# A change to a kernel

A Trainium2 kernel in Tile. Each change is traced through the code before it is run; then its result is given, and at the end why.

## The inputs

From the reference program:

~~~python
D_MODEL = 2048
BATCH = 1
SEQ = 256
DEPTH = 1
CHUNK = 64
N_META = 16
EPS = 1e-5
ALPHA = (2 * DEPTH) ** 0.25
BETA = (8 * DEPTH) ** -0.25
MIX_WIDTH = D_MODEL
MIX_A = MIX_WIDTH // 2
MIX_B = MIX_WIDTH - MIX_A
A_HEAD_DIM = 128
A_HEADS = MIX_A // A_HEAD_DIM
A_KV_RANK = 256
IDX_HEADS = 16
IDX_DIM = 64
TOPK_MAX = 256
Q_BLOCK = 128
REL_BUCKETS = 32
REL_MAX_DIST = 128
G_HEADS = 4
G_VAL_DIM = MIX_B // G_HEADS
G_KEY_DIM = G_VAL_DIM // 2
G_GATE_RANK = 16
G_GATE_NORM = 16.0
P_HEADS = 8
P_NKEYS = 128
P_NEXPERTS = P_NKEYS * P_NKEYS
P_QDIM = 256
P_TOPK = 16
P_BLOCK = 256
SPLITS = (A_HEADS * A_HEAD_DIM,
          A_KV_RANK,
          IDX_HEADS * IDX_DIM,
          IDX_DIM,
          IDX_HEADS,
          G_HEADS * G_KEY_DIM,
          G_HEADS * G_KEY_DIM,
          G_HEADS * G_VAL_DIM,
          G_GATE_RANK,
          G_HEADS * G_VAL_DIM)
IN_COLS = sum(SPLITS)
kernel_name = 'hybrid_dsa_gla_peer_stream_encoder'
_drawn_inputs = setup_inputs
def setup_inputs(seed: int = 0) -> dict:
    key = jax.random.key(seed)
    ks = jax.random.split(key, 20)
    f32 = jnp.float32
    def nrm(k, shape, scale):
        return jax.random.normal(k, shape, f32) * scale
    return {
        'x': nrm(ks[0], (BATCH, SEQ, D_MODEL), 1.0),
        'meta_tokens': nrm(ks[1], (N_META, D_MODEL), 1.0),
        'ln0_g': 1.0 + nrm(ks[2], (D_MODEL,), 0.02),
        'ln0_b': nrm(ks[3], (D_MODEL,), 0.02),
        'rel_bias': nrm(ks[4], (REL_BUCKETS, A_HEADS), 0.5),
        'w_in': nrm(ks[5], (DEPTH, D_MODEL, IN_COLS), D_MODEL ** -0.5),
        'w_uk': nrm(ks[6], (DEPTH, A_HEADS, A_KV_RANK, A_HEAD_DIM), A_HEAD_DIM ** -0.5),
        'w_uv': nrm(ks[7], (DEPTH, A_HEADS, A_KV_RANK, A_HEAD_DIM), A_KV_RANK ** -0.5),
        'w_gk2': nrm(ks[8], (DEPTH, G_GATE_RANK, G_HEADS * G_KEY_DIM), G_GATE_RANK ** -0.5),
        'b_gk': nrm(ks[9], (DEPTH, G_HEADS * G_KEY_DIM), 0.1),
        'gla_norm_g': 1.0 + nrm(ks[10], (DEPTH, G_VAL_DIM), 0.02),
        'w_out': nrm(ks[11], (DEPTH, MIX_WIDTH, D_MODEL), BETA * MIX_WIDTH ** -0.5),
        'ln1_g': 1.0 + nrm(ks[12], (DEPTH, D_MODEL), 0.02),
        'ln1_b': nrm(ks[13], (DEPTH, D_MODEL), 0.02),
        'w_pq': nrm(ks[14], (DEPTH, D_MODEL, P_HEADS * P_QDIM), D_MODEL ** -0.5),
        'sub_keys': nrm(ks[15], (DEPTH, P_HEADS, 2, P_NKEYS, P_QDIM // 2), (P_QDIM // 2) ** -0.5),
        'u_tab': nrm(ks[16], (DEPTH, P_NEXPERTS, D_MODEL), D_MODEL ** -0.5),
        'v_tab': nrm(ks[17], (DEPTH, P_NEXPERTS, D_MODEL), BETA * P_HEADS ** -0.5),
        'ln2_g': 1.0 + nrm(ks[18], (DEPTH, D_MODEL), 0.02),
        'ln2_b': nrm(ks[19], (DEPTH, D_MODEL), 0.02),
    }
def setup_inputs(seed=0):
    import zlib
    import numpy as np
    out = dict(_drawn_inputs(seed))
    spreads = {}
    factors = {'b_gk': 4.405, 'gla_norm_g': 19.332, 'ln2_g': 22.971, 'ln2_b': 23.523, 'rel_bias': 4.792}
    for name, (base, spread) in spreads.items():
        noise = np.random.default_rng([zlib.crc32(name.encode()), seed]).standard_normal(out[name].shape)
        drawn = base * np.exp(spread * noise) if base else spread * noise
        out[name] = __import__('jax').numpy.asarray(drawn.astype(out[name].dtype))
    for name, factor in factors.items():
        out[name] = (out[name] * factor).astype(out[name].dtype)
    return out
~~~

## The kernel

This version passes the check below. Parts that the changes do not touch are left out, as marked.

~~~python
from collections import deque
from contextlib import ExitStack, nullcontext
import numpy as np
import concourse.bass as bass
import concourse.tile as tile
from concourse import mybir
from concourse._compat import with_exitstack
F32 = mybir.dt.float32
F32R = mybir.dt.float32r
F16 = mybir.dt.float16
BF16 = mybir.dt.bfloat16
U8 = mybir.dt.uint8
U32 = mybir.dt.uint32
AF = mybir.ActivationFunctionType
ALU = mybir.AluOpType
AX = mybir.AxisListType
P = 128
D = 2048
KT = 16
NM = 16
S = 256
L = NM + S
EPS = 1e-5
ALPHA = 2.0 ** 0.25
NEG = -3.0e38
TOPK = 64
KTILES = ((0, 16), (16, 144), (144, 272))
XM = 4 * NM
GW = 4 * L
BLOCKS = (24, 24, 16, 24, 24, 16)
AHEAD = 3
STARTS = tuple(sum(BLOCKS[:i]) for i in range(len(BLOCKS)))
POOL_PART = 1024
NPOOL, GAP, GAP2 = 2, 7, 7
NACT, WARM = 3, 4
@with_exitstack
def hybrid_layer(ctx: ExitStack, tc: tile.TileContext, a: dict):
# ... lines 38 to 40 left out
    const = ctx.enter_context(tc.tile_pool(name="const", bufs=1))
    st = ctx.enter_context(tc.tile_pool(name="st", bufs=1))
    g = ctx.enter_context(tc.tile_pool(name="g", bufs=1))
    sm = ctx.enter_context(tc.tile_pool(name="sm", bufs=2))
    psp = ctx.enter_context(tc.tile_pool(name="psp", bufs=8, space=bass.MemoryType.PSUM))
    dram = ctx.enter_context(tc.tile_pool(name="dram", bufs=1, space=bass.MemoryType.DRAM))
    def psum():
        return psp.tile([P, 512], F32, name="ps")
    def tmp():
        return sm.tile([P, L], F32, name="tmp", bufs=6)
# ... lines 51 to 54 left out
    def add(gen, gap=1, alone=False):
        queue.append((gen, gap, alone))
# ... lines 57 to 60 left out
    def advance(u):
        with ExitStack() as es:
            for n, ins in ((behind[0], subs), (abehind[0], acts)):
                if n and len(ins) >= n:
                    es.enter_context(tc.issue_after(ins[-n].ins))
            next(u)
# ... lines 67 to 82 left out
    def drain():
        while queue or active:
            step()
# ... lines 86 to 88 left out
    def load(src):
        raw = st.tile([P, D], F32, name="raw", bufs=3)
        nc.sync.dma_start(out=raw, in_=src)
        return raw
    homes = {}
    def load_split(src):
        return split(load(src), homes.pop(id(src), None))
    def split(raw, home=None):
        order = tc.keep_in_program_order if pinned[0] else lambda ins: ins
        if home is None:
            wh = st.tile([P, D], F32R, name="wh", bufs=2)
            wl = st.tile([P, D], F32R, name="wl", bufs=2)
# ... lines 101 to 103 left out
        H = D // 2
        acts.append(order(nc.scalar.copy(out=wh[:, :H], in_=raw[:, :H])))
# ... lines 106 to 110 left out
        def rest():
            acts.append(nc.scalar.copy(out=wh[:, H:], in_=raw[:, H:]))
            if cut > H:
                subs.append(order(nc.vector.tensor_tensor(out=wl[:, H:cut], in0=raw[:, H:cut], in1=wh[:, H:cut].bitcast(F32), op=ALU.subtract)))
            if cut < D:
                lo = max(cut, H)
                nc.gpsimd.tensor_tensor(out=wl[:, lo:], in0=raw[:, lo:], in1=wh[:, lo:].bitcast(F32), op=ALU.subtract)
# ... lines 118 to 121 left out
    def tick(i=0):
        if i == 1:
            while rests:
                rests.pop()()
        step()
    def run(tiles, after=()):
        srcs = [t[0] for t in tiles] + list(after)
        for i, (src, use) in enumerate(tiles):
            w = ahead.pop() if ahead else load_split(src)
            while rests:
                rests.pop()()
            if i + 1 < len(srcs):
                ahead.append(load_split(srcs[i + 1]))
            use(*w)
    def mm3(out, wh, wl, ah, al, first, last):
        nc.tensor.matmul(out, wh, ah, start=first, stop=False)
        nc.tensor.matmul(out, wh, al, start=False, stop=False)
        nc.tensor.matmul(out, wl, ah, start=False, stop=last)
    def project(wh, wl, hT, lo, hi):
        ps = psum()[:, :hi - lo]
        for kt in range(KT):
            ks = slice(kt * P, (kt + 1) * P)
            mm3(ps, wh[:, ks], wl[:, ks], hT[:, kt, 0, lo:hi], hT[:, kt, 1, lo:hi], kt == 0, kt == KT - 1)
            if kt % 4 == 3 and kt < KT - 1:
                tick(kt // 4)
        return ps
    def project_wide(wh, wl, hT):
        ps = psum()
# ... lines 150 to 158 left out
        low, out = tmp(), tmp()
        nc.scalar.copy(out=low[:, :S], in_=ps[:, S:])
        nc.vector.tensor_tensor(out=out[:, :S], in0=ps[:, :S], in1=low[:, :S], op=ALU.add)
        return out[:, :S]
    ident = const.tile([P, P], F32, name="ident")
    lnp = const.tile([P, 4, KT], F32, name="lnp")
    def rsqrt_eps(out, v, scale):
        with tc.high_priority(offset=300):
            n, m = out.shape
            w = sm.tile([P, 4, 8], F32, name="rsq")
            vv, vn, r, t = (w[:n, i, :m] for i in range(4))
            k = 2.0 ** 26
            nc.vector.tensor_scalar(out=vv, in0=v, scalar1=scale * k, scalar2=EPS * k, op0=ALU.mult, op1=ALU.add)
            nc.vector.tensor_scalar(out=vn, in0=v, scalar1=-scale * k, scalar2=-EPS * k, op0=ALU.mult, op1=ALU.add)
            nc.vector.tensor_scalar(out=r.bitcast(U32), in0=vv.bitcast(U32), scalar1=-0.5, scalar2=float(0x5F3759DF), op0=ALU.mult, op1=ALU.add)
            for it, c in enumerate((3.0, 12.0, 768.0)):
                if m == 1:
                    nc.vector.scalar_tensor_tensor(out=t, in0=r, scalar=vn, in1=r, op0=ALU.mult, op1=ALU.mult)
                else:
                    nc.vector.tensor_tensor(out=t, in0=vn, in1=r, op=ALU.mult)
                    nc.vector.tensor_tensor(out=t, in0=t, in1=r, op=ALU.mult)
                nc.vector.scalar_tensor_tensor(out=out if it == 2 else r, in0=t, scalar=c, in1=r, op0=ALU.add, op1=ALU.mult)
    def stats(stt, xt, n, i):
        nc.vector.bn_stats(out=stt[:n, i], in_=xt[:n, i * 512:(i + 1) * 512])
    def normalize(xt, m, r):
        for c in range(4):
            xc = xt[:, c * 512:(c + 1) * 512]
            ins = nc.vector.tensor_scalar(out=xc, in0=xc, scalar1=m, scalar2=r, op0=ALU.subtract, op1=ALU.mult)
        subs.append(ins)
    def to_split(ps_ap, kt, gi, hT, lo):
        full = tmp()[:, :S]
        nc.scalar.activation(out=full, in_=ps_ap, func=AF.Identity, scale=lnp[:, gi, kt:kt + 1], bias=lnp[:, gi + 1, kt:kt + 1])
        nc.vector.tensor_copy(out=hT[:, kt, 0, lo:lo + S], in_=full)
        (nc.gpsimd if kt in (5, 7, 9, 11, 13, 15) else nc.vector).tensor_tensor(out=hT[:, kt, 1, lo:lo + S], in0=full, in1=hT[:, kt, 0, lo:lo + S].bitcast(F32), op=ALU.subtract)
    mem = g.tile([P, 24064], F32, name="mem")
    arena = mem[:, :7424]
    off = [7424]
    def take(*shape):
        n = int(np.prod(shape))
        v = mem[:, off[0]:off[0] + n]
        off[0] += n
        if len(shape) == 2:
            v = v.rearrange("p (a b) -> p a b", b=shape[1])
        if len(shape) == 3:
            v = v.rearrange("p (a b c) -> p a b c", b=shape[1], c=shape[2])
        return v
    ws = [arena[:, i * GW:(i + 1) * GW] for i in range(6)]
    band = arena[:, :2176].rearrange("p (h k) -> p h k", h=8)
    kT = arena[:, 2176:4352].rearrange("p (h k) -> p h k", h=8)
    vA = arena[:, 4352:].rearrange("p (i c) -> p i c", i=3)
    misc, ikT, iw = take(L), take(L), take(2, 16)
    iqT, ckvT, aqT, yB = take(8, S), take(2, L), take(8, S), take(8, S)
    yA = aqT
    o = aqT.rearrange("p (t h) v -> p t h v", t=2)
    gkT, vG, gqT, b, kd = take(GW), take(3, 1024), take(4, S), take(GW), take(3, 512)
    AT = [take(4, P) for t in range(2)]
    rst = take(GW // 2).bitcast(BF16)
    wu2 = mem[:, off[0] - 9376:off[0] - 9376 + 2 * D]
    wu = [mem[:, off[0] - 9376 + D * i:off[0] - 9376 + D * (i + 1)] for i in range(2)]
    bx = b[:, XM:]
    gqx = gqT.rearrange("p h s -> p (h s)")
    gkx = gkT[:, XM:]
    def gview(tl):
        return tl[:, :XM].rearrange("p (h m) -> p h m", h=4), tl[:, XM:].rearrange("p (h s) -> p h s", h=4)
    def cview(ap, w):
        return ap.rearrange("p (c m) -> p c m", m=w)
    w_in = a["w_in"]
    xm, junk = arena[:NM, 4096:6144], mem[:NM, 12800:14848]
    xs = [arena[:, t * D:(t + 1) * D] for t in range(2)]
    mT = arena[:, 6144:6400].rearrange("p (k t) -> p k t", k=KT)
    nc.sync.dma_start(out=xm, in_=a["meta_tokens"])
    for t in range(2):
        for c in range(2):
            cs = slice(c * D // 2, (c + 1) * D // 2)
            nc.sync.dma_start(out=xs[t][:, cs], in_=a["x"][t * P:(t + 1) * P, cs])
    for dst, src in ((ident, "c_ident"), (mT, "m_t"), (lnp, "lnp")):
        nc.sync.dma_start(out=dst, in_=a[src])
    nc.gpsimd.memset(rst, 1.0)
    nc.gpsimd.memset(cview(rst[:, :XM], NM)[:, :, 0:1], 0.0)
    nc.gpsimd.memset(cview(rst[:, XM:], 64)[:, :, 0:1], 0.0)
    for t in range(2):
        nc.gpsimd.memset(AT[t], 0.0)
    negI = const.tile([P, P], BF16, name="negI")
    flip = const.tile([P, P], F32, name="flip")
    wgk = mem[:, 8512:9024]
    glp = const.tile([P, 6], F32, name="glp")
    lev = const.tile([P, 7, P], U8, name="lev")
    levf = mem[:, 11264:12160]
    nc.gpsimd.dma_start(out=wgk[64:80], in_=a["w_gk2"])
    nc.gpsimd.dma_start(out=glp, in_=a["gla_p"])
    pool_part[0] = D
    w0 = st.tile([P, D], F32, name="raw", bufs=3)
    for c in range(2):
        cs = slice(c * D // 2, (c + 1) * D // 2)
        nc.sync.dma_start(out=w0[:, cs], in_=w_in[0][:, cs])
    mvs = const.tile([P, 2, 3], F32, name="mvs")
    nc.gpsimd.memset(mvs, 1.0)
    part = sm.tile([P, 4], F32, name="part")
    nc.scalar.activation(out=junk, in_=xm, func=AF.Identity, accum_out=part[:NM, 0:1])
    nc.scalar.mul(out=part[:NM, 1:2], in_=part[:NM, 0:1], mul=-1.0 / D)
    nc.scalar.mul(out=mvs[:NM, 0, 1:2], in_=part[:NM, 0:1], mul=1.0 / D)
    nc.scalar.activation(out=junk, in_=xm, func=AF.Square, bias=part[:NM, 1:2], accum_out=part[:NM, 2:3])
    nc.scalar.mul(out=mvs[:NM, 1, 1:2], in_=part[:NM, 2:3], mul=1.0 / D)
    hT = g.tile([P, KT, 2, L], F32R, name="actT")
    mst = sm.tile([P, 2, NM], F32, name="mst")
    def rows_to_banks(rows, pss, t, use=None):
        for kt in range(KT):
            ps = pss[kt // 2][:, kt % 2 * S:]
            nc.tensor.transpose(out=ps[:, t * P:(t + 1) * P], in_=rows[:, kt * P:(kt + 1) * P], identity=ident)
            if use and kt % 2:
                for k in (kt - 1, kt):
                    to_split(pss[kt // 2][:, k % 2 * S:k % 2 * S + S], k, *use)
    pss = [psum() for _ in range(8)]
    for t in range(2):
        stt = sm.tile([P, 4, 6], F32, name="bnst")
        for c in range(4):
            stats(stt, xs[t], P, c)
        m, r = mvs[:, 0, 2 * t:2 * t + 1], mvs[:, 1, 2 * t:2 * t + 1]
        nc.vector.bn_aggr(out=mvs[:, :, 2 * t], in_=stt)
        if t == 0:
            rsqrt_eps(mvs[:, 1, 1:2], mvs[:, 1, 1:2], 1.0)
            rsqrt_eps(r, r, 1.0)
            for _ in range(WARM):
                nc.tensor.matmul(pss[0][:24], stt.rearrange("p c k -> p (c k)"), AT[0].rearrange("p h k -> p (h k)"), start=True, stop=True)
            for x in range(2):
                col = arena[:NM, 6400 + P * x:6400 + P * (x + 1)]
                nc.scalar.copy(out=col, in_=mvs[:NM, x, 1:2].broadcast_to([NM, P]))
                nc.tensor.matmul(pss[7][:, P + x * NM:P + (x + 1) * NM], col, ident[:NM, :NM], start=True, stop=True)
            nc.scalar.copy(out=mst, in_=pss[7][:, P:P + 2 * NM].rearrange("p (x t) -> p x t", x=2))
            nc.vector.scalar_tensor_tensor(out=part[:, 3:4], in0=m, scalar=-1.0, in1=r, op0=ALU.mult, op1=ALU.mult)
            for c in range(4):
                xc = xs[t][:, c * 512:(c + 1) * 512]
                if c < NACT:
                    nc.scalar.activation(out=xc, in_=xc, func=AF.Identity, scale=r, bias=part[:, 3:4])
                else:
                    nc.gpsimd.tensor_scalar(out=xc, in0=xc, scalar1=m, scalar2=r, op0=ALU.subtract, op1=ALU.mult)
            ahead.append(split(w0))
            rests.pop()()
        else:
            rsqrt_eps(r, r, 1.0)
            normalize(xs[t], m, r)
        if t == 0:
            rows_to_banks(xs[0], pss, 0)
    for op, v in ((ALU.subtract, mst[:, 0:1]), (ALU.mult, mst[:, 1:2]), (ALU.mult, lnp[:, 0].unsqueeze(2)), (ALU.add, lnp[:, 1].unsqueeze(2))):
        nc.vector.tensor_tensor(out=mT, in0=mT, in1=v.broadcast_to([P, KT, NM]), op=op)
    nc.scalar.copy(out=hT[:, :, 0, :NM], in_=mT)
    nc.vector.tensor_tensor(out=hT[:, :, 1, :NM], in0=mT, in1=hT[:, :, 0, :NM].bitcast(F32), op=ALU.subtract)
    rows_to_banks(xs[1], pss, 1, (0, hT, NM))
    pool_part[0] = 0
    pinned[0] = True
    bvd = dram.tile([8, 400], F32, name="bvd")
    def parameters():
        rb = yB[:32, 0, :8]
        nc.gpsimd.dma_start(out=rb, in_=a["rel_bias"])
        oneh = yB.rearrange("p h s -> p (h s)")[:32, 256:656]
        nc.gpsimd.dma_start(out=oneh, in_=a["c_bucket"])
        nc.gpsimd.dma_start(out=flip, in_=a["c_flip"])
        nc.gpsimd.dma_start(out=levf, in_=a["c_lev"])
        for _ in range(10):
            yield
        nc.scalar.mul(out=negI, in_=ident, mul=-1.0e30)
        ps = psum()
        nc.tensor.matmul(ps[:8, :400], rb, oneh, start=True, stop=True)
        yield
        bv = yB.rearrange("p h s -> p (h s)")[:8, 768:1168]
        nc.vector.tensor_copy(out=bv, in_=ps[:8, :400])
        nc.gpsimd.dma_start(out=bvd, in_=bv)
        nc.gpsimd.tensor_copy(out=lev.rearrange("p l i -> p (l i)"), in_=levf)
    gd = dram.tile([P, P, S], F32, name="gd")
    def zero_fill():
        z = mem[:, 10048:10048 + S]
        nc.gpsimd.memset(z, 0.0)
        rows = gd.rearrange("(n a) p t -> n p a t", a=8)
        for n in range(16):
            nc.sync.dma_start(out=rows[n], in_=z[:, :S].unsqueeze(1).broadcast_to([P, 8, S]))
            for _ in range(6):
                yield
    def use_misc(wh, wl):
        ps = project(wh, wl, hT, 0, L)
        nc.scalar.copy(out=misc, in_=ps)
        nc.vector.tensor_copy(out=ikT[:64], in_=ps[:64])
        nc.gpsimd.dma_start(out=ikT[64:], in_=ikT[:64])
        step()
    def index_weights():
        ps = psum()
        for t in range(2):
            nc.tensor.transpose(out=ps[:, t * 16:(t + 1) * 16], in_=misc[96:112, NM + t * P:NM + (t + 1) * P], identity=ident[96:112, 96:112])
        yield
        nc.vector.tensor_copy(out=iw, in_=ps[:, :32].rearrange("p (t i) -> p t i", t=2))
    def use_gk(h):
        def f(wh, wl):
            ps = project(wh, wl, hT, 0, L)
            m, x = gview(gkT)
            nc.scalar.copy(out=m[:, h], in_=ps[:, :NM])
            nc.scalar.copy(out=x[:, h], in_=ps[:, NM:])
            step()
        return f
    def use_gv(j):
        def f(wh, wl):
            ps = project(wh, wl, hT, 0, L)
            gvT = tmp()
            nc.scalar.copy(out=gvT, in_=ps)
            active.append(turn(j, gvT))
            step()
        return f
    def turn(j, gvT):
        yield
        ps = psum()
        for i, (k0, k1) in enumerate(KTILES):
            nc.tensor.transpose(out=ps[:k1 - k0, i * P:(i + 1) * P], in_=gvT[:, k0:k1], identity=ident)
        yield
        nc.scalar.copy(out=vG[:16, 0, j * P:(j + 1) * P], in_=ps[:16, :P])
        nc.scalar.copy(out=vG[:, 1:, j * P:(j + 1) * P], in_=ps[:, P:3 * P].rearrange("p (i d) -> p i d", i=2))
    def use_copy(dst, lo, scale=1.0):
        def f(wh, wl):
            nc.scalar.mul(out=dst, in_=project(wh, wl, hT, lo, L), mul=scale)
            step()
        return f
    def use_aq(h):
        def f(wh, wl):
            nc.scalar.mul(out=aqT[:, h], in_=project(wh, wl, hT, NM, L), mul=128.0 ** -0.5)
            for t in range(2):
                add(attend(h, t), 2)
            step()
        return f
    def use_go(j):
        def f(wh, wl):
            ps = project(wh, wl, hT, NM, L)
            sl = tmp()
            nc.scalar.activation(out=sl[:, :S], in_=ps, func=AF.Silu)
            nc.vector.tensor_tensor(out=yB[:, j], in0=yB[:, j], in1=sl[:, :S], op=ALU.mult)
            step()
        return f
    el = const.tile([P, 16], F32, name="el")
    def gates():
        zb, e1 = ws[0], ws[1]
        zm, zx = gview(zb)
        pss = []
        for h in range(4):
            ps = psum()
            nc.tensor.matmul(ps[:, :L], wgk[64:80, h * P:(h + 1) * P], misc[64:80], start=True, stop=True)
            pss.append(ps)
        yield
        for h, ps in enumerate(pss):
            nc.vector.tensor_scalar(out=zm[:, h], in0=ps[:, :NM], scalar1=glp[:, h:h + 1], scalar2=None, op0=ALU.add)
            nc.vector.tensor_scalar(out=zx[:, h], in0=ps[:, NM:L], scalar1=glp[:, h:h + 1], scalar2=None, op0=ALU.add)
        yield
        nc.scalar.activation(out=e1, in_=zb, func=AF.Abs)
        yield
        nc.scalar.activation(out=e1, in_=e1, func=AF.Exp, scale=-1.0)
        yield
        nc.scalar.activation(out=e1, in_=e1, func=AF.Ln, bias=1.0)
        yield
        yield
        nc.vector.scalar_tensor_tensor(out=zb, in0=zb, scalar=0.0, in1=e1, op0=ALU.min, op1=ALU.subtract)
        nc.vector.tensor_tensor_scan(out=b, data0=rst, data1=zb, initial=0.0, op0=ALU.mult, op1=ALU.add)
        yield
        e2 = ws[2]
        for lo, n, w in ((0, 4, NM), (XM, 16, 64)):
            v = cview(b[:, lo:lo + n * w], w)
            nc.vector.tensor_tensor(out=cview(e2[:, lo:lo + n * w], w), in0=v, in1=v[:, :, w - 1:w].broadcast_to([P, n, w]), op=ALU.subtract)
        yield
        nc.scalar.activation(out=e2, in_=e2, func=AF.Exp, scale=-1.0 / 16)
        nc.scalar.activation(out=el, in_=cview(bx, 64)[:, :, 63:64].rearrange("p c m -> p (c m)"), func=AF.Exp, scale=1.0 / 16)
    def decayed_keys():
        e2 = ws[2]
        nc.vector.tensor_tensor(out=e2, in0=e2, in1=gkT, op=ALU.mult)
        yield
        e2m, e2x = gview(e2)
        pss = []
        for i in range(3):
            ps = psum()
            n = NM if i == 0 else P
            for h in range(4):
                src = e2m[:, h] if i == 0 else e2x[:, h, (i - 1) * P:i * P]
                nc.tensor.transpose(out=ps[:n, h * P:(h + 1) * P], in_=src, identity=ident)
            pss.append(ps[:n])
        yield
        for i, ps in enumerate(pss):
            nc.scalar.copy(out=kd[:ps.shape[0], i], in_=ps)
    def level(li, s_):
        if s_:
            dd, ql, kl = (ws[3 * ((li + 1) % 2) + q][:, :1024] for q in range(3))
            v = cview(bx, 2 * s_)
            nc.vector.tensor_tensor(out=cview(dd, 2 * s_), in0=v, in1=v[:, :, s_ - 1:s_].broadcast_to([P, 512 // s_, 2 * s_]), op=ALU.subtract)
            yield
            nc.scalar.activation(out=dd, in_=dd, func=AF.Abs)
            yield
            nc.scalar.activation(out=dd, in_=dd, func=AF.Exp, scale=-1.0 / 16)
            yield
            nc.vector.tensor_tensor(out=ql, in0=dd, in1=gqx, op=ALU.mult)
            nc.vector.tensor_tensor(out=kl, in0=dd, in1=gkx, op=ALU.mult)
            yield
            yield
        else:
            ql, kl = gqx, gkx
        pss = []
        for t in range(2):
            ps = psum()
            for h in range(4):
                cs = slice(h * S + t * P, h * S + (t + 1) * P)
                nc.tensor.matmul(ps[:, h * P:(h + 1) * P], kl[:, cs], ql[:, cs], start=True, stop=True)
            pss.append(ps)
        yield
        for t, ps in enumerate(pss):
            nc.vector.copy_predicated(out=AT[t], mask=lev[:, li:li + 1, :].broadcast_to([P, 4, P]), data=ps.rearrange("p (h i) -> p h i", h=4))
    eb = ws[0][:, :1024]
    Sb = [ws[i][:, :1024].rearrange("p (h v) -> p h v", h=4) for i in (1, 2)]
    ss = const.tile([P, 8], F32, name="ss")
    rs = const.tile([P, 8], F32, name="rs")
    def queries_decayed():
        nc.scalar.activation(out=eb, in_=bx, func=AF.Exp, scale=1.0 / 16)
        yield
        nc.vector.tensor_tensor(out=eb, in0=eb, in1=gqx, op=ALU.mult)
    def chunk(c):
        new, old = Sb[c % 2], Sb[(c + 1) % 2]
        ti, r0, r1 = (0, 0, NM) if c == 0 else (1 + (c - 1) // 2, 64 * ((c - 1) % 2), 64 * ((c - 1) % 2) + 64)
        t = c // 2
        pss = []
        for hp in range(2):
            ps = psum()
            for h in (2 * hp, 2 * hp + 1):
                q = (h % 2) * 256
                nc.tensor.matmul(ps[:, q:q + 256], kd[r0:r1, ti, h * P:(h + 1) * P], vG[r0:r1, ti, h * 256:(h + 1) * 256], start=True, stop=True)
                pss.append(ps[:, q:q + 256])
        yield
        for h, ps in enumerate(pss):
            if c == 0:
                nc.vector.tensor_copy(out=new[:, h], in_=ps)
            else:
                nc.vector.scalar_tensor_tensor(out=new[:, h], in0=old[:, h], scalar=el[:, h * 4 + c - 1:h * 4 + c], in1=ps, op0=ALU.mult, op1=ALU.add)
        yield
        rows = slice(64 * (c % 2), 64 * (c % 2) + 64)
        pss = []
        for h in range(4):
            if h % 2 == 0:
                ps = psum()
            po = ps[rows, (h % 2) * 256:(h % 2) * 256 + 256]
            c0 = h * S + c * 64
            nc.tensor.matmul(po, AT[t][:, h, rows], vG[:, 1 + t, h * 256:(h + 1) * 256], start=True, stop=False)
            nc.tensor.matmul(po, eb[:, c0:c0 + 64], new[:, h], start=False, stop=True)
            pss.append(po)
        yield
        for h, po in enumerate(pss):
            nc.scalar.copy(out=o[rows, t, h], in_=po)
            sq = tmp()
            nc.scalar.activation(out=sq[rows, :256], in_=o[rows, t, h], func=AF.Square, accum_out=ss[rows, t * 4 + h:t * 4 + h + 1])
    def out_norm():
        rsqrt_eps(rs, ss, 1.0 / 256)
        yield
        yield
        for t in range(2):
            for h in range(4):
                nc.vector.tensor_scalar(out=o[:, t, h], in0=o[:, t, h], scalar1=rs[:, t * 4 + h:t * 4 + h + 1], scalar2=None, op0=ALU.mult)
            yield
        yield
        yield
    def out_transposed(h):
        pss = []
        for hf in range(2):
            ps = psum()
            for t in range(2):
                nc.tensor.transpose(out=ps[:, t * P:(t + 1) * P], in_=o[:, t, h, hf * P:(hf + 1) * P], identity=ident)
            pss.append(ps)
        yield
        for hf, ps in enumerate(pss):
            nc.scalar.mul(out=yB[:, 2 * h + hf], in_=ps[:, :S], mul=glp[:, 4 + hf:5 + hf])
    rband = arena[:, 4352:6528].rearrange("p (h k) -> p h k", h=8)
    def load_bands():
        bva = bvd[:, :]
        nc.gpsimd.dma_start(out=rband, in_=bass.AP(bva.tensor, bva.offset, [[1, P], [400, 8], [1, L]]))
        nc.gpsimd.dma_start(out=wu[0], in_=a["w_uk"])
        nc.gpsimd.dma_start(out=wu[1], in_=a["w_uv"])
        yield
    def bands(hs):
        pss = []
        for h in hs:
            ps = psum()
            nc.tensor.matmul(ps[:, :L], flip, rband[:, h], start=True, stop=True)
            pss.append(ps)
        yield
        for h, ps in zip(hs, pss):
            nc.scalar.copy(out=band[:, h], in_=ps[:, :L])
    def keys(hs):
        pss = []
        for h in hs:
            ps = psum()
            for r in range(2):
                nc.tensor.matmul(ps[:, :L], wu[0][:, (r * 8 + h) * P:(r * 8 + h + 1) * P], ckvT[:, r], start=r == 0, stop=r == 1)
            pss.append(ps)
        yield
        for h, ps in zip(hs, pss):
            nc.scalar.copy(out=kT[:, h], in_=ps[:, :L])
    def values(i):
        k0, k1 = KTILES[i]
        pss = []
        for c in range(2):
            ps = psum()
            for r in range(2):
                nc.tensor.matmul(ps[:k1 - k0], ckvT[:, r, k0:k1], wu[1][:, r * 1024 + c * 512:r * 1024 + (c + 1) * 512], start=r == 0, stop=r == 1)
            pss.append(ps)
        yield
        for c, ps in enumerate(pss):
            nc.scalar.copy(out=vA[:k1 - k0, i, c * 512:(c + 1) * 512], in_=ps[:k1 - k0])
    score = [sm.tile([P, L], F32, name="acc") for _ in range(2)]
    work = [sm.tile([P, L], F32, name="work") for _ in range(2)]
    nsel = [sm.tile([P, L], BF16, name="nsel") for _ in range(2)]
# ... lines 566 to 568 left out
        pss = []
# ... lines 570 to 576 left out
        for ps in pss:
# ... lines 578 to 586 left out
    def choose(t):
        nk = KTILES[t + 1][1]
        acc, wk = score[t], work[t]
        nc.vector.memset(acc[:64, nk - 64:nk], NEG)
        for i in range(TOPK // 8):
            m8 = sm.tile([P, 8], F32, name="m8")
            src = acc if i == 0 else wk
            nc.vector.max(out=m8, in_=src[:, :nk])
            nc.vector.match_replace(out=wk[:, :nk], in_to_replace=m8, in_values=src[:, :nk], imm_value=-3.2e38)
            if i % 2:
                yield
        nc.vector.tensor_tensor(out=nsel[t][:, :nk], in0=wk[:, :nk], in1=acc[:, :nk], op=ALU.is_equal)
    def attend(h, t):
        nk = KTILES[t + 1][1]
        qs = slice(t * P, (t + 1) * P)
        yield
        ps = psum()
        nc.tensor.matmul(ps[:, :nk], aqT[:, h, qs], kT[:, h, :nk], start=True, stop=False)
        nc.tensor.matmul(ps[:, :nk], negI, nsel[t][:, :nk], start=False, stop=True)
        yield
        lg = tmp()
        mx = sm.tile([P, 4], F32, name="mx", bufs=4)
        nc.vector.tensor_tensor_reduce(out=lg[:, :nk], in0=ps[:, :nk], in1=band[:, h, L - nk:], scale=1.0, scalar=NEG,
                                       op0=ALU.add, op1=ALU.max, accum_out=mx[:, 0:1])
        nc.vector.tensor_scalar(out=mx[:, 1:2], in0=mx[:, 0:1], scalar1=-1.0, scalar2=None, op0=ALU.mult)
        yield
        nc.scalar.activation(out=lg[:, :nk], in_=lg[:, :nk], func=AF.Exp, bias=mx[:, 1:2], accum_out=mx[:, 2:3])
        yield
        nc.vector.reciprocal(out=mx[:, 3:4], in_=mx[:, 2:3])
        nc.vector.tensor_scalar(out=lg[:, :nk], in0=lg[:, :nk], scalar1=mx[:, 3:4], scalar2=None, op0=ALU.mult)
        yield
        yield
        pst = psum()
        for i in range(t + 2):
            k0, k1 = KTILES[i]
            nc.tensor.transpose(out=pst[:k1 - k0, i * P:(i + 1) * P], in_=lg[:, k0:k1], identity=ident)
        yield
        pT = sm.tile([P, 3, P], F32, name="pT")
        nc.scalar.copy(out=pT[:16, 0], in_=pst[:16, :P])
        nc.scalar.copy(out=pT[:, 1:t + 2], in_=pst[:, P:(t + 2) * P].rearrange("p (i q) -> p i q", q=P))
        yield
        ps = psum()
        for i in range(t + 2):
            k0, k1 = KTILES[i]
# ... lines 631 to 634 left out
    def residual():
        xrows = a["x"].rearrange("(t p) d -> t p d", p=P)
        for t in range(2):
            nc.gpsimd.dma_start(out=xr[:, t], in_=xrows[t])
            for _ in range(6):
                yield
            tc.keep_in_program_order(nc.vector.tensor_scalar(out=xr[:, t], in0=xr[:, t], scalar1=mvs[:, 0, 2 * t:2 * t + 1], scalar2=mvs[:, 1, 2 * t:2 * t + 1],
                                                             op0=ALU.subtract, op1=ALU.mult))
        for i, op in ((0, ALU.mult), (1, ALU.add)):
            row = mem[:, 18784 + D * i:18784 + D * (i + 1)]
            nc.gpsimd.dma_start(out=row, in_=a["ln_rows"][i:i + 1, :].broadcast_to([P, D]))
            for _ in range(4):
                yield
            for t in range(2):
                nc.gpsimd.tensor_tensor(out=xr[:, t], in0=xr[:, t], in1=row, op=op)
    w_out = [a["w_out"][c, q] for c in range(4) for q in range(4)]
    run([(w_in[0], use_misc)], [w_in[1]])
    pool_part[0] = 0
    pinned[0] = False
    add(gates())
    beside.append(zero_fill())
    add(index_weights())
    add(parameters())
    run([(w_in[1 + h], use_gk(h)) for h in range(4)], [w_in[5]])
    add(decayed_keys(), 3)
    run([(w_in[5 + h], use_copy(gqT[:, h], NM, 128.0 ** -0.5)) for h in range(4)], [w_in[9]])
    for li, s_ in ((6, 0), (0, 32), (1, 16), (2, 8), (3, 4), (4, 2), (5, 1)):
        add(level(li, s_), 4)
    run([(w_in[9 + j], use_gv(j)) for j in range(8)], [w_in[17]])
    add(queries_decayed(), alone=True)
    for c in range(4):
        add(chunk(c), alone=True)
    add(out_norm(), alone=True)
    for h in range(4):
        add(out_transposed(h), alone=h == 0)
    add(load_bands(), alone=True)
    run([(w_in[17 + j], use_copy(iqT[:, j], NM)) for j in range(8)], [w_in[25]])
    run([(w_in[25 + j], use_copy(ckvT[:, j], 0)) for j in range(2)], [w_in[27]])
    for t in range(2):
        for q in range(4):
            add(index_heads(t, range(4 * q, 4 * q + 4)), 1)
            add((bands, keys)[t](range(2 * q, 2 * q + 2)))
        add(choose(t), alone=True)
    for i in range(3):
        add(values(i))
    run([(w_in[27 + j], use_go(j)) for j in range(8)], [w_in[35]])
    drain()
    beside.append(residual())
    run([(w_in[35 + j], use_aq(j)) for j in range(8)], [w_out[2]])
    yT = hT
    def split_y(src, k0):
        for i in range(4):
            ks, js = slice(k0 + 2 * i, k0 + 2 * i + 2), slice(2 * i, 2 * i + 2)
            nc.scalar.copy(out=yT[:, ks, 0, :S], in_=src[:, js])
            nc.vector.tensor_tensor(out=yT[:, ks, 1, :S], in0=src[:, js], in1=yT[:, ks, 0, :S].bitcast(F32), op=ALU.subtract)
    pm = {}
    st1 = [sm.tile([P, 4, 6], F32, name="bnst") for _ in range(2)]
    QS = (2, 3, 0, 1)
    def use_out(c, q):
        first, last = q == QS[0], q == QS[3]
        def half(t, tiles):
            ts_ = slice(t * P, (t + 1) * P)
            for qq, (wh, wl) in tiles:
                for k in range(4):
                    ks, kt = slice(k * 512, (k + 1) * 512), (4 * qq + k + 8) % KT
                    nc.tensor.matmul(pm[c][t], yT[:, kt, 0, ts_], wh[:, ks], start=qq == QS[0] and k == 0, stop=False)
                    nc.tensor.matmul(pm[c][t], yT[:, kt, 0, ts_], wl[:, ks], start=False, stop=False)
# ... lines 702 to 704 left out
            if last:
                cs = slice(c * 512, (c + 1) * 512)
                nc.vector.scalar_tensor_tensor(out=xr[:, t, cs], in0=xr[:, t, cs], scalar=ALPHA, in1=pm[c][t], op0=ALU.mult, op1=ALU.add)
                stats(st1[t], xr[:, t], P, c)
                if c == 3:
                    mv = sm.tile([P, 2], F32, name="bnmv")
# ... lines 711 to 714 left out
                    else:
                        nb_ = sm.tile([P, 1], F32, name="nb")
                        nc.vector.scalar_tensor_tensor(out=nb_, in0=mv[:, 0:1], scalar=-1.0, in1=mv[:, 1:2], op0=ALU.mult, op1=ALU.mult)
                        for cc in range(4):
                            xc = xr[:, t, cc * 512:(cc + 1) * 512]
                            nc.scalar.activation(out=xc, in_=xc, func=AF.Identity, scale=mv[:, 1:2], bias=nb_)
        def f(*w):
            if first:
                pm[c] = [psum(), psum()]
                if c == 0:
                    split_y(yB, 0)
# ... lines 726 to 740 left out
    hT = g.tile([P, KT, 2, L], F32R, name="actT")
    pss = [psum() for _ in range(8)]
# ... lines 743 to 760 left out
    def top16(v, i, src, n):
        wk = sm.tile([P, 256], F32, name="wk", tag="acc")
        nc.vector.max(out=v[:, :8], in_=src)
        nc.vector.match_replace(out=wk[:, :n], in_to_replace=v[:, :8], in_values=src, imm_value=-3.2e38)
        nc.vector.max(out=v[:, 8:], in_=wk[:, :n])
        nc.vector.max_index(out=i[:, :8], in_max=v[:, :8], in_values=src)
        nc.vector.max_index(out=i[:, 8:], in_max=v[:, 8:], in_values=wk[:, :n])
    qh = {}
    def use_pq(j):
        def f(wh, wl):
            qh[j] = tmp()
            nc.scalar.copy(out=qh[j][:, :S], in_=project(wh, wl, hT, 0, S))
            if j % 2:
                for t in range(2):
                    active.append(scores(j // 2, t))
            step()
        return f
    def scores(h, t):
        yield
        ps = psum()
# ... lines 781 to 784 left out
        nc.scalar.copy(out=sc, in_=ps[:, :256])
# ... lines 786 to 790 left out
    def choose_experts(h, t, sc):
        v16 = sm.tile([P, 2, 16], F32, name="v16")
        hs = slice(h * 16, (h + 1) * 16)
        for c in range(2):
            top16(v16[:, c], ix[:, t, c, hs], sc[:, c * P:(c + 1) * P], P)
            yield
        cand = sm.tile([P, 256], F32, name="cand", tag="work")
        nc.vector.tensor_tensor(out=cand.rearrange("p (a b) -> p a b", a=16), in0=v16[:, 0].unsqueeze(2).broadcast_to([P, 16, 16]),
                                in1=v16[:, 1].unsqueeze(1).broadcast_to([P, 16, 16]), op=ALU.add)
        yield
        top16(tv[:, t, hs], pos[:, t, hs], cand, 256)
    def weights(h):
        hs = slice(h * 16, (h + 1) * 16)
        z = sm.tile([P, 2, 2], F32, name="z")
        nc.scalar.mul(out=z[:, :, 0:1], in_=tv[:, :, h * 16:h * 16 + 1], mul=-1.0)
        for t in range(2):
            nc.scalar.activation(out=tv[:, t, hs], in_=tv[:, t, hs], func=AF.Exp, bias=z[:, t, 0:1], accum_out=z[:, t, 1:2])
        yield
        nc.vector.reciprocal(out=z[:, :, 1:2], in_=z[:, :, 1:2])
        nc.vector.tensor_tensor(out=tv[:, :, hs], in0=tv[:, :, hs], in1=z[:, :, 1:2].broadcast_to([P, 2, 16]), op=ALU.mult)
# ... lines 811 to 839 left out
    def use_u(dst, wide):
        def f(wh, wl):
            nc.scalar.activation(out=dst, in_=project_wide(wh, wl, hT) if wide else project(wh, wl, hT, 0, S), func=AF.Gelu_apprx_tanh)
            step()
        return f
    def block(j):
        return max(k for k in range(len(BLOCKS)) if STARTS[k] <= j)
    pv = []
    st2 = [sm.tile([P, 4, 6], F32, name="bnst") for _ in range(2)]
    wv = {}
    def weigh(j):
# ... lines 851 to 857 left out
        for k in range(2):
            if j + k == P - 3:
                wh_, wl_ = (spare[0][:, lo:lo + S] for lo in (4 * D, 4 * D + S))
            elif j + k == P - 4:
                w2 = sm.tile([P, 2, S], F32R, name="wv", tag="pT")
                wh_, wl_ = w2[:, 0], w2[:, 1]
            else:
                wh_ = g.tile([P, S], F32R, name="vwh", bufs=2)
                wl_ = g.tile([P, S], F32R, name="vwl", bufs=2)
# ... lines 867 to 908 left out
    def ln2_finish(t):
        mv = sm.tile([P, 2], F32, name="bnmv")
        nm = sm.tile([P, 1], F32, name="nb")
# ... lines 912 to 920 left out
        for c in (0, 1):
            nc.vector.scalar_tensor_tensor(out=x[c], in0=x[c], scalar=m, in1=gr[c], op0=ALU.subtract, op1=ALU.mult)
        for c in (3, 2):
            nc.scalar.activation(out=x[c], in_=x[c], func=AF.Identity, scale=r)
        for c in (0, 1):
            nc.vector.scalar_tensor_tensor(out=x[c], in0=x[c], scalar=r, in1=br[c], op0=ALU.mult, op1=ALU.add)
        nc.gpsimd.tensor_tensor(out=x[3], in0=x[3], in1=br[3], op=ALU.add)
        nc.vector.tensor_tensor(out=x[2], in0=x[2], in1=br[2], op=ALU.add)
        for c in (0, 1, 2, 3):
# ... lines 930 to 933 left out
    pool_part[0] = POOL_PART
    late[0] = True
    run([(w_pq[0], use_pq(0))], [w_pq[1]])
    late[0] = False
# ... lines 938 to 942 left out
    def affines():
        rows = [mem[:, 8192 + D * i:8192 + D * (i + 1)] for i in range(2)]
        for i in range(2):
            nc.sync.dma_start(out=rows[i], in_=a["ln_rows"][2 + i:3 + i, :].broadcast_to([P, D]))
        for _ in range(4):
            yield
        for row, op in zip(rows, (ALU.mult, ALU.add)):
            for t in range(2):
                for c in range(4):
                    cs = slice(c * 512, (c + 1) * 512)
                    nc.vector.tensor_tensor(out=acc[:, t, cs], in0=acc[:, t, cs], in1=row[:, cs], op=op)
                    yield
    beside.append(affines())
    def u_tiles(k):
        return [(u_tab[STARTS[k] + i], use_u(act[k % AHEAD][:, i], k > 0)) for i in range(BLOCKS[k])]
    nb = len(BLOCKS)
    uu = sum((u_tiles(k) for k in range(AHEAD)), [])
    run(uu, [v_tab[0]])
    drain()
    behind[0] = abehind[0] = 0
    for k in range(nb):
        more = k + AHEAD < nb
        last = k + 1 == nb
        if last:
            for i in range(2):
                nc.sync.dma_start(out=row2[i], in_=a["ln_rows"][4 + i:5 + i, :].broadcast_to([P, D]))
        tiles = [(v_tab[j], use_v(j)) for j in range(STARTS[k], STARTS[k] + BLOCKS[k])]
        if last:
            spare.append(g.tile([P, KT, 2, L], F32R, name="actT").rearrange("p k x t -> p (k x t)"))
            for i in range(2):
                homes[id(tiles[i - 4][0])] = [spare[0][:, lo:lo + D] for lo in (2 * D * i, 2 * D * i + D)]
        run(tiles, [] if last else [u_tab[STARTS[k + AHEAD]] if more else v_tab[STARTS[k + 1]]])
        if more:
            run(u_tiles(k + AHEAD), [v_tab[STARTS[k + 1]]])
            drain()
def level_masks():
    j, i = np.arange(P)[:, None], np.arange(P)[None, :]
    m = []
    for s in (32, 16, 8, 4, 2, 1):
        m.append((j // (2 * s) == i // (2 * s)) & (j % (2 * s) < s) & (i % (2 * s) >= s))
    m.append(j == i)
    return np.ascontiguousarray(np.stack(m, 1).astype(np.float32).reshape(P, 7 * P))
def bucket_onehot():
    rel = np.arange(400) - 271
    n = np.abs(rel)
    nf = np.maximum(n, 1).astype(np.float32)
    large = 8 + (np.log(nf / np.float32(8)) / np.float32(np.log(16.0)) * np.float32(8)).astype(np.int32)
    b = np.where(rel > 0, 16, 0) + np.where(n < 8, n, np.minimum(large, 15))
    return (b[None, :] == np.arange(32)[:, None]).astype(np.float32)
def layouts(i):
    f = lambda v: np.ascontiguousarray(v)
    o = {}
    o["x"] = i["x"][0]
    o["meta_tokens"] = i["meta_tokens"]
    o["m_t"] = f(i["meta_tokens"].reshape(NM, KT, P).transpose(2, 1, 0))
    rows = np.stack([i["ln0_g"], i["ln0_b"], i["ln1_g"][0], i["ln1_b"][0], i["ln2_g"][0], i["ln2_b"][0]])
    o["ln_rows"] = f(rows)
    o["lnp"] = f(rows[:4].reshape(4, KT, P).transpose(2, 0, 1))
    w = i["w_in"][0]
    off = np.cumsum((0, 1024, 256, 1024, 64, 16, 512, 512, 1024, 16, 1024))
    names = ("aq", "ckv", "iq", "ik", "iw", "gq", "gk", "gv", "gr", "go")
    c = {n: w[:, off[j]:off[j + 1]] for j, n in enumerate(names)}
    z = np.zeros((D, 16), w.dtype)
    misc = np.concatenate([c["ik"], c["gr"], z, c["iw"], z], 1)
    allw = np.concatenate([misc, c["gk"], c["gq"], c["gv"], c["iq"], c["ckv"], c["go"], c["aq"]], 1)
    n = allw.shape[1] // P
    o["w_in"] = f(allw.reshape(KT, P, n, P).transpose(2, 1, 0, 3).reshape(n, P, D))
    o["rel_bias"] = i["rel_bias"]
    o["w_uk"] = f(i["w_uk"][0].reshape(8, 2, P, P).transpose(2, 1, 0, 3).reshape(P, D))
    o["w_uv"] = f(i["w_uv"][0].reshape(8, 2, P, P).transpose(2, 1, 0, 3).reshape(P, D))
    o["w_out"] = f(i["w_out"][0].reshape(4, 4, P, 4, 512).transpose(3, 0, 2, 1, 4).reshape(4, 4, P, D))
    o["w_pq"] = f(i["w_pq"][0].reshape(KT, P, 16, P).transpose(2, 1, 0, 3).reshape(16, P, D))
    o["sub_keys"] = f(i["sub_keys"][0].transpose(3, 0, 1, 2).reshape(P, D))
    o["u_tab"] = f(i["u_tab"][0].reshape(P, P, KT, P).transpose(0, 3, 2, 1).reshape(P, P, D))
    o["v_tab"] = i["v_tab"][0].reshape(P, P, D)
    o["c_iota"] = f(np.concatenate([np.broadcast_to(np.arange(16, dtype=np.float32), (P, 16)), np.arange(S, dtype=np.float32).reshape(2, P).T], 1))
    o["w_gk2"] = i["w_gk2"][0]
    o["gla_p"] = f(np.concatenate([i["b_gk"][0].reshape(4, P), i["gla_norm_g"][0].reshape(2, P)], 0).T)
    o["c_flip"] = np.ascontiguousarray(np.eye(P, dtype=np.float32)[::-1])
    o["c_lev"] = level_masks()
    o["c_bucket"] = bucket_onehot()
    o["c_ident"] = np.eye(P, dtype=np.float32)
    return o
def kernel(**inputs):
    import concourse.bacc as bacc
    from concourse.bass_utils import run_bass_kernel_spmd
    nc = bacc.Bacc("TRN2", target_bir_lowering=False, num_devices=1)
    arrays = layouts({k: np.asarray(v) for k, v in inputs.items()})
    aps = {n: nc.dram_tensor(n, v.shape, mybir.dt.from_np(v.dtype), kind="ExternalInput").ap() for n, v in arrays.items()}
    aps["out"] = nc.dram_tensor("out", (S, D), F32, kind="ExternalOutput").ap()
    with tile.TileContext(nc) as tc:
        hybrid_layer(tc, aps)
    r = run_bass_kernel_spmd(nc, [arrays], core_ids=[0])
    return np.asarray(r.results[0]["out"]).reshape(1, S, D)
~~~

## The check

Each version is built for the chip and then run in the instruction-level simulator with its race detector on. The run must end, and the outputs must be finite and agree with the reference within bounds. A version can fail by a data race, a semaphore race, a deadlock, NaN or inf, wrong values, a read of memory that it has not written, or a refusal by the build. The simulator fills memory that was never written with NaN and refuses most reads of bytes that still belong to an earlier tile. Tile gives a tile its slot at its first write; tiles of one tag take their slots in the order in which the code first writes them, while other ready work may be reordered; a deadlock over slots is found when the kernel is built.

## Change 1, to the kernel above

~~~diff
--- before.py
+++ after.py
@@ -236,8 +236,6 @@
     nc.gpsimd.memset(rst, 1.0)
     nc.gpsimd.memset(cview(rst[:, :XM], NM)[:, :, 0:1], 0.0)
     nc.gpsimd.memset(cview(rst[:, XM:], 64)[:, :, 0:1], 0.0)
-    for t in range(2):
-        nc.gpsimd.memset(AT[t], 0.0)
     negI = const.tile([P, P], BF16, name="negI")
     flip = const.tile([P, P], F32, name="flip")
     wgk = mem[:, 8512:9024]
@@ -279,7 +277,7 @@
             rsqrt_eps(mvs[:, 1, 1:2], mvs[:, 1, 1:2], 1.0)
             rsqrt_eps(r, r, 1.0)
             for _ in range(WARM):
-                nc.tensor.matmul(pss[0][:24], stt.rearrange("p c k -> p (c k)"), AT[0].rearrange("p h k -> p (h k)"), start=True, stop=True)
+                nc.tensor.matmul(pss[0][:24], stt.rearrange("p c k -> p (c k)"), rst, start=True, stop=True)
             for x in range(2):
                 col = arena[:NM, 6400 + P * x:6400 + P * (x + 1)]
                 nc.scalar.copy(out=col, in_=mvs[:NM, x, 1:2].broadcast_to([NM, P]))
@@ -436,35 +434,47 @@
         yield
         for i, ps in enumerate(pss):
             nc.scalar.copy(out=kd[:ps.shape[0], i], in_=ps)
+    ss = const.tile([P, 8], F32, name="ss")
+    one = const.tile([P, 1], F32, name="one")
+    def diagonal():
+        pr = ws[3][:, :1024]
+        nc.vector.tensor_tensor(out=pr, in0=gqx, in1=gkx, op=ALU.mult)
+        nc.gpsimd.memset(one, 1.0)
+        yield
+        ps = psum()
+        for t in range(2):
+            for h in range(4):
+                nc.tensor.matmul(ps[:, t * 4 + h:t * 4 + h + 1], pr[:, h * S + t * P:h * S + (t + 1) * P], one, start=True, stop=True)
+        yield
+        nc.scalar.copy(out=ss, in_=ps[:, :8])
+        yield
+        for t in range(2):
+            nc.vector.tensor_tensor(out=AT[t], in0=ident.unsqueeze(1).broadcast_to([P, 4, P]), in1=ss[:, t * 4:t * 4 + 4].unsqueeze(2).broadcast_to([P, 4, P]), op=ALU.mult)
     def level(li, s_):
-        if s_:
-            dd, ql, kl = (ws[3 * ((li + 1) % 2) + q][:, :1024] for q in range(3))
-            v = cview(bx, 2 * s_)
-            nc.vector.tensor_tensor(out=cview(dd, 2 * s_), in0=v, in1=v[:, :, s_ - 1:s_].broadcast_to([P, 512 // s_, 2 * s_]), op=ALU.subtract)
-            yield
-            nc.scalar.activation(out=dd, in_=dd, func=AF.Abs)
-            yield
-            nc.scalar.activation(out=dd, in_=dd, func=AF.Exp, scale=-1.0 / 16)
-            yield
-            nc.vector.tensor_tensor(out=ql, in0=dd, in1=gqx, op=ALU.mult)
-            nc.vector.tensor_tensor(out=kl, in0=dd, in1=gkx, op=ALU.mult)
-            yield
-            yield
-        else:
-            ql, kl = gqx, gkx
-        pss = []
+        dd, ql, kl = (ws[3 * ((li + 1) % 2) + q][:, :1024] for q in range(3))
+        ql = ql[:, :512]
+        later = lambda ap: cview(ap, 2 * s_)[:, :, s_:]
+        v = cview(bx, 2 * s_)
+        nc.vector.tensor_tensor(out=cview(dd, 2 * s_), in0=v, in1=v[:, :, s_ - 1:s_].broadcast_to([P, 512 // s_, 2 * s_]), op=ALU.subtract)
+        yield
+        nc.scalar.activation(out=dd, in_=dd, func=AF.Abs)
+        yield
+        nc.scalar.activation(out=dd, in_=dd, func=AF.Exp, scale=-1.0 / 16)
+        yield
+        nc.vector.tensor_tensor(out=cview(ql, s_), in0=later(dd), in1=later(gqx), op=ALU.mult)
+        nc.vector.tensor_tensor(out=kl, in0=dd, in1=gkx, op=ALU.mult)
+        yield
+        yield
+        ps = psum().rearrange("p (t h i) -> p t h i", t=2, h=4)
         for t in range(2):
-            ps = psum()
             for h in range(4):
-                cs = slice(h * S + t * P, h * S + (t + 1) * P)
-                nc.tensor.matmul(ps[:, h * P:(h + 1) * P], kl[:, cs], ql[:, cs], start=True, stop=True)
-            pss.append(ps)
-        yield
-        for t, ps in enumerate(pss):
-            nc.vector.copy_predicated(out=AT[t], mask=lev[:, li:li + 1, :].broadcast_to([P, 4, P]), data=ps.rearrange("p (h i) -> p h i", h=4))
+                nc.tensor.matmul(ps[:, t, h], kl[:, h * S + t * P:h * S + (t + 1) * P], ql[:, (h * 2 + t) * 64:(h * 2 + t + 1) * 64], start=True, stop=True)
+        yield
+        for t in range(2):
+            at, mask = (ap.rearrange("p h (n w) -> p h n w", w=2 * s_)[:, :, :, s_:] for ap in (AT[t], lev[:, li:li + 1, :].broadcast_to([P, 4, P])))
+            nc.vector.copy_predicated(out=at, mask=mask, data=ps[:, t].rearrange("p h (n w) -> p h n w", w=s_))
     eb = ws[0][:, :1024]
     Sb = [ws[i][:, :1024].rearrange("p (h v) -> p h v", h=4) for i in (1, 2)]
-    ss = const.tile([P, 8], F32, name="ss")
     rs = const.tile([P, 8], F32, name="rs")
     def queries_decayed():
         nc.scalar.activation(out=eb, in_=bx, func=AF.Exp, scale=1.0 / 16)
@@ -658,7 +668,8 @@
     run([(w_in[1 + h], use_gk(h)) for h in range(4)], [w_in[5]])
     add(decayed_keys(), 3)
     run([(w_in[5 + h], use_copy(gqT[:, h], NM, 128.0 ** -0.5)) for h in range(4)], [w_in[9]])
-    for li, s_ in ((6, 0), (0, 32), (1, 16), (2, 8), (3, 4), (4, 2), (5, 1)):
+    add(diagonal(), 4)
+    for li, s_ in ((0, 32), (1, 16), (2, 8), (3, 4), (4, 2), (5, 1)):
         add(level(li, s_), 4)
     run([(w_in[9 + j], use_gv(j)) for j in range(8)], [w_in[17]])
     add(queries_decayed(), alone=True)
~~~

### Trace

1. The diff, in order.
 - The two gpsimd memsets of `AT[0]` and `AT[1]` go.
 - The WARM matmul takes `rst` as moving operand instead of the flattened `AT[0]`; output stays `pss[0][:24]`.
 - `ss` moves up, and const tile `one` [128,1] F32 is new.
 - `diagonal()` is new: it writes `ws[3]`, `one`, one PSUM tile, `ss` and both `AT[t]`.
 - `level` loses its `s_ == 0` branch, packs the queries into 512 columns, uses one PSUM bank and copies only later halves.
 - The schedule replaces `level(6, 0)` by `diagonal()`, gap 4.

2. Removed memsets: who writes `AT` before it is read? The old WARM matmul read `AT[0]`, and now reads `rst`. The next touch is `diagonal`: `tensor_tensor(out=AT[t], in0=ident.unsqueeze(1).broadcast_to([P, 4, P]), in1=ss[...]...)`. It writes all 4 x 128 columns of each `AT[t]`, zeros off the diagonal. The level copies then change part of them. No unwritten byte is left for `chunk`. Closed by the full-width write.

3. Is `rst` written before the WARM matmul? `nc.gpsimd.memset(rst, 1.0)` and two zero memsets stand above it in program order under the same view, so Tile orders them. The value does not matter, since transposes later overwrite `pss[0]`. The bytes are initialised.

4. Does `rst` have a shape the matmul can take? `GW = 4 * L = 4 * 272 = 1088`. `rst = take(GW // 2).bitcast(BF16)` takes 544 fp32 words per partition, which as BF16 are 1088 elements. Other uses agree: `cview(rst[:, XM:], 64)` covers 1024 elements after `XM` = 64, and `tensor_tensor_scan(out=b, data0=rst, data1=zb)` pairs it with `b = take(GW)`, 1088 wide. So the call passes:
 - stationary: `stt.rearrange("p c k -> p (c k)")`, [128, 24] F32;
 - moving: `rst`, [128, 1088] BF16;
 - output: `pss[0][:24]`, [24, 512] F32.
 The moving operand has 1088 columns, the output 512. The old operand was 4 x 128 = 512 columns and fitted exactly. The Trainium skill, on TensorE matmul and the clock gate, gives a moving maximum of 128 x 512 for all dtypes, and its PSUM page limits one matmul output to one 2 KiB bank, 512 fp32. 1088 fp32 would need 4352 bytes, over two banks. Nothing slices `rst`, unlike the slices used elsewhere. This call is not a legal instruction: operand and output widths disagree, and the moving operand is over the limit.

5. A second oddity in the same call is an F32 stationary operand beside a BF16 moving one. Other printed matmuls pair F32 with F32 or F32R with F32R, except `negI` with `nsel`, both BF16. The Trainium skill does not say whether a mixed pair is allowed. Step 4 does not depend on it.

6. Is that call always traced? It stands under `if t == 0:` and `for _ in range(WARM)` with `WARM` = 4. The first trip occurs while the kernel is being built, before any simulation.

7. `diagonal`: `pr = ws[3][:, :1024]` is gqx times gkx, both 1024 wide in (h, s) order. The matmul has stationary `pr[:, h*256 + t*128 : +128]` [128,128] and moving `one` [128,1], output `ps[:, t*4+h]`, one column: it sums over the key dimension per token, so row i gets q_i·k_i. First trip t=0,h=0 takes columns 0:128 to ps column 0; the last, t=1,h=3, takes 896:1024 to column 7. `one` is written by gpsimd in SBUF ahead of its use. `ss` takes eight columns by ScalarE, then feeds `AT[t][p,h,i] = ident[p,i]*ss[p,t*4+h]`. Values match the removed diagonal level.

8. Does the early use of `ss` collide with `chunk`? `chunk` writes it by `accum_out` later, with `alone=True` in the queue, and Tile tracks the write against the reads here. `out_norm` reads only after all eight row-halves and columns are rewritten: c=0..3, rows 0:64 or 64:128, t = c//2. No stale value survives.

9. `level` packing. For s=32, `later(gqx)` is [P,16,32], and `cview(ql, 32)` is 512/32 = 16 groups of 32. For s=4 it is 128 groups of 4; for s=1, 512 of 1. Each 128-token span (h,t) contributes 64 columns starting at (h*2+t)*64, because h*S + t*128 halves to exactly that. The last is 448:512. PSUM is 2*4*64 = 512 columns, one bank. Every matmul is its own `start=True, stop=True` group on disjoint columns, so cleared bits lose no partial sum.

10. Predicated copy: `AT[t]` as [P,4,n,w=2s] sliced `s_:` gives [P,4,64/s,s]; `ps[:, t]` is [P,4,64] viewed as [P,4,64/s,s]. They match for s=32 (n=2) and s=1 (n=64). `level_masks` requires `i % (2 * s) >= s`, so the skipped halves hold only zeros in the mask. Nothing selected is missed.

11. Order and workspace. `level(0, 32)` uses ws[3..5], overwriting `pr` after the diagonal matmuls read it; the accesses are tracked. `diagonal` has three yields and `level` has six, so with gap 4 the `AT` write precedes the first predicated copy in program order. The body of `step` is left out, but `level`'s six yields leave ample margin.

12. Weighing. The new level and diagonal arithmetic closes throughout. The WARM matmul does not: 1088 BF16 columns go into a 512-column fp32 bank view, on every build, before any instruction is simulated. The forecast is a refusal by the build at that line. A small chance remains that the builder lets it through.

Verdict before the run: the build refuses it (chance of passing: 4 in 100).

### Result

The version was refused by the build.

~~~text
AssertionError: matmul output free dimension mismatch: expected 1088 (rhs free dimension), but got 512
  line 1045, in kernel: hybrid_layer(tc, aps)
  line 280, in hybrid_layer: nc.tensor.matmul(pss[0][:24], stt.rearrange("p c k -> p (c k)"), rst, start=True, stop=True)
~~~

## Trying a fix

Step 4 found this: the message's 1088 is the width of `rst`, 4 * 272 BF16 elements, and its 512 is the width of `pss[0][:24]`. With the output kept at `pss[0][:24]`, the repair must supply 512 initialised columns; an F32 view of `rst` also removes the mixed dtypes of step 5.

~~~diff
--- before.py
+++ after.py
@@ -278,5 +278,5 @@
             rsqrt_eps(r, r, 1.0)
             for _ in range(WARM):
-                nc.tensor.matmul(pss[0][:24], stt.rearrange("p c k -> p (c k)"), rst, start=True, stop=True)
+                nc.tensor.matmul(pss[0][:24], stt.rearrange("p c k -> p (c k)"), rst.bitcast(F32)[:, :512], start=True, stop=True)
             for x in range(2):
                 col = arena[:NM, 6400 + P * x:6400 + P * (x + 1)]
~~~

The 1088 BF16 elements become 544 F32 words, of which 512 match the output. All were set by the memsets, and pairs of BF16 ones or zeros read as finite F32 values; the transposes overwrite the product. The new risk is the second bitcast. The refusal also hid everything after it, chiefly `ident.unsqueeze(1)` and the four-dimensional predicated copies, whose shapes agree. A pass is likely. Chance of passing: 85 in 100.

The patched version passed the check.

The run confirms that the build accepts 512 F32 columns of `rst`, and that the rest of the change passes; the patched version was not run on a chip. The patch cures the fault for the check and gives up no part of the change. It does not show whether an F32 and BF16 pair would be accepted, since the same edit made both operands F32. A 512-column F32 slice of `xs[0]` was another candidate operand.

## Why change 1 failed

The deciding rule is the builder's: outside FP8 DoubleRow, a matmul output's free size must equal that of the moving operand, as the message states. The Trainium skill's PSUM and TensorE pages set a second limit, 512 fp32 output columns in one bank, so a wider output would not be allowed either. Before the change the flattened `AT[0]` protected the call, because its four heads of 128 columns fill the bank exactly.

On a chip. The build refuses this version, so no program exists and nothing reaches a chip.

The trace in hindsight. Step 4 decided it, and its widths hold. Step 6 correctly places the refusal at build.

Step 8 miscounts: "all eight row-halves and columns" should be 16 half-columns, since four chunks times four heads write eight columns in two halves each. Its conclusion stands.

Step 5 left open an F32 stationary operand beside a BF16 moving one. The message does not settle that, and the patched version avoids it with an F32 view. The pass is consistent with steps 7 to 10, since the patched version keeps `diagonal` and the packed `level` as the change wrote them. Step 11 rested partly on the left-out body of `step`.

To carry over. When a matmul operand is swapped for another buffer, even in a warm-up whose result is discarded, recount its free size after any bitcast and compare it with the output's free size and the 512-column limit.
